# A change to a kernel

A Trainium2 kernel in Tile. Each change is traced through the code before it is run; then its result is given, and at the end why.

## The inputs

From the reference program:

~~~python
D_MODEL = 1024
BATCH = 1
SEQ = 256
DEPTH = 2
N_MIXERS = 3
GDN_DK = 128
GDN_DV = 128
GDN_HEADS = D_MODEL // GDN_DK
GDN_CONV = 4
GDN_CHUNK = 64
GDN_QK = GDN_HEADS * GDN_DK
GDN_V = GDN_HEADS * GDN_DV
GDN_IN = 2 * GDN_QK + 2 * GDN_V + 2 * GDN_HEADS
MOBA_DH = 128
MOBA_HEADS = D_MODEL // MOBA_DH
MOBA_BLOCK = 256
MOBA_TOPK = 3
MOBA_QBLOCK = 16
ROPE_THETA = 500000.0
ROPE_DIMS = MOBA_DH // 4
RET_DK = 256
RET_DV = 512
RET_HEADS = D_MODEL // RET_DK
RET_CHUNK = 128
XPOS_BASE = 10000.0
D_FF = ((8 * D_MODEL + 3 * 256 - 1) // (3 * 256)) * 256
DEEPNORM_ALPHA = (2 * DEPTH) ** 0.25
DEEPNORM_BETA = (8 * DEPTH) ** -0.25
LN_EPS = 1e-5
NORM_EPS = 1e-6
NEG_INF = -1e30
F32 = jnp.float32
kernel_name = 'hybrid_gdn_moba_retention_deepnorm'
_drawn_inputs = setup_inputs
def setup_inputs(seed: int = 0) -> dict:
    key = jax.random.key(seed)
    ks = jax.random.split(key, 24)
    n_a = len(range(0, DEPTH, N_MIXERS))
    n_b = len(range(1, DEPTH, N_MIXERS))
    n_c = len(range(2, DEPTH, N_MIXERS))
    def dense(k, shape, fan_in, gain=1.0):
        return jax.random.normal(k, shape, F32) * (gain * fan_in ** -0.5)
    def gain(k, shape):
        return 1.0 + 0.02 * jax.random.normal(k, shape, F32)
    x = jax.random.normal(ks[0], (BATCH, SEQ, D_MODEL), F32)
    a_w_in = dense(ks[1], (n_a, D_MODEL, GDN_IN), D_MODEL)
    a_conv = dense(ks[2], (n_a, GDN_CONV, 2 * GDN_QK + GDN_V), GDN_CONV)
    a_a_log = jnp.log(jax.random.uniform(ks[3], (n_a, GDN_HEADS), F32, 1.0, 16.0))
    dt = jnp.exp(jax.random.uniform(ks[4], (n_a, GDN_HEADS), F32, math.log(1e-3), math.log(1e-1)))
    a_dt_bias = dt + jnp.log(-jnp.expm1(-dt))
    a_norm_g = gain(ks[5], (n_a, GDN_DV))
    a_w_out = dense(ks[6], (n_a, GDN_V, D_MODEL), GDN_V, DEEPNORM_BETA)
    b_w_qkv = dense(ks[7], (n_b, D_MODEL, 3 * MOBA_HEADS * MOBA_DH), D_MODEL)
    b_w_out = dense(ks[8], (n_b, MOBA_HEADS * MOBA_DH, D_MODEL), MOBA_HEADS * MOBA_DH, DEEPNORM_BETA)
    c_w_in = dense(ks[9], (n_c, D_MODEL, 2 * RET_HEADS * RET_DK + 2 * RET_HEADS * RET_DV), D_MODEL)
    c_gn_g = gain(ks[10], (n_c, RET_HEADS * RET_DV))
    c_w_out = dense(ks[11], (n_c, RET_HEADS * RET_DV, D_MODEL), RET_HEADS * RET_DV, DEEPNORM_BETA)
    f_w13 = dense(ks[12], (DEPTH, D_MODEL, 2 * D_FF), D_MODEL)
    f_w2 = dense(ks[13], (DEPTH, D_FF, D_MODEL), D_FF, DEEPNORM_BETA)
    ln1_g = gain(ks[14], (DEPTH, D_MODEL))
    ln1_b = 0.02 * jax.random.normal(ks[15], (DEPTH, D_MODEL), F32)
    ln2_g = gain(ks[16], (DEPTH, D_MODEL))
    ln2_b = 0.02 * jax.random.normal(ks[17], (DEPTH, D_MODEL), F32)
    return {'x': x, 'a_w_in': a_w_in, 'a_conv': a_conv, 'a_a_log': a_a_log, 'a_dt_bias': a_dt_bias,
            'a_norm_g': a_norm_g, 'a_w_out': a_w_out, 'b_w_qkv': b_w_qkv, 'b_w_out': b_w_out,
            'c_w_in': c_w_in, 'c_gn_g': c_gn_g, 'c_w_out': c_w_out, 'f_w13': f_w13, 'f_w2': f_w2,
            'ln1_g': ln1_g, 'ln1_b': ln1_b, 'ln2_g': ln2_g, 'ln2_b': ln2_b}
def setup_inputs(seed=0):
    import zlib
    import numpy as np
    out = dict(_drawn_inputs(seed))
    spreads = {}
    factors = {'a_norm_g': 21.988}
    for name, (base, spread) in spreads.items():
        noise = np.random.default_rng([zlib.crc32(name.encode()), seed]).standard_normal(out[name].shape)
        drawn = base * np.exp(spread * noise) if base else spread * noise
        out[name] = jnp.asarray(drawn.astype(out[name].dtype))
    for name, factor in factors.items():
        out[name] = (out[name] * factor).astype(out[name].dtype)
    return out
~~~

## The kernel

This version passes the check below.

~~~python
import math
from contextlib import ExitStack
import numpy as np
import concourse.bass as bass
import concourse.tile as tile
from concourse import mybir
from concourse._compat import with_exitstack
F32 = mybir.dt.float32
F32R = mybir.dt.float32r
AF = mybir.ActivationFunctionType
OP = mybir.AluOpType
AX = mybir.AxisListType
P = 128
D = 1024
SEQ = 256
NT = SEQ // P
KT = D // P
H = 8
HC = 2 * H
DFF = 2816
NFF = DFF // P
ALPHA = 4.0 ** 0.25
SCALE = 128.0 ** -0.5
NEG = -1e30
WCOLS = 2048
NB8 = 9
DEBUG = True
NT2 = 6
NRAW = 3
NHL = 4
NPIECE = 4
NCHUNK = 102
LN_W0 = 2
LN_W1 = 1
@with_exitstack
def trunk_kernel(ctx: ExitStack, tc: tile.TileContext, xT, xtok, wst, wgate, conv, alog, dtb,
                 normg, lnp, lnpT, rope, out):
    nc = tc.nc
    cst = ctx.enter_context(tc.tile_pool(name="cst", bufs=1))
    wp = ctx.enter_context(tc.tile_pool(name="wp", bufs=1))
    big = ctx.enter_context(tc.tile_pool(name="big", bufs=1))
    wk = ctx.enter_context(tc.tile_pool(name="wk", bufs=2))
    psum = ctx.enter_context(tc.tile_pool(name="psum", bufs=1, space=bass.MemoryType.PSUM))
    dram = ctx.enter_context(tc.tile_pool(name="dram", bufs=1, space=bass.MemoryType.DRAM))
    ctx.enter_context(tc.manual_schedule())
    def b8(name, shape, dtype=F32):
        return big.tile(shape, dtype, tag="b8", name=name, bufs=NB8)
    def t2(name, shape=(P, 512)):
        return wk.tile(list(shape), F32, tag="t2", name=name, bufs=NT2)
    def bank(tag, name):
        return psum.tile([P, 512], F32, tag=tag, name=name, bufs=4)
    def quad(tag, name):
        return bank(tag, name).rearrange("p (a b) -> p a b", a=4)
    def act(out_, in_, func=AF.Copy, **kw):
        nc.scalar.activation(out_, in_, func, **kw)
    def tt(out_, a, b, op):
        nc.vector.tensor_tensor(out_, a, b, op=op)
    def stt(out_, a, s, b, op0, op1, **kw):
        nc.vector.scalar_tensor_tensor(out_, a, s, b, op0=op0, op1=op1, **kw)
    def split(hi, lo, src):
        act(hi, src)
        tt(lo, src, hi.bitcast(F32), OP.subtract)
    class Stream:
        def __init__(self):
            self.raw, self.hi, self.lo = {}, {}, {}
            self.loaded = self.piece = self.freed = 0
        def load(self):
            i = self.loaded
            self.loaded += 1
            self.raw[i] = wp.tile([P, WCOLS], F32, tag="raw", name=f"raw{i}", bufs=NRAW)
            n = 4 if i < 1 else 1
            w = WCOLS // n
            for s in range(n):
                nc.sync.dma_start(self.raw[i][:, s * w:(s + 1) * w], wst[i, :, s * w:(s + 1) * w])
        def step(self, n):
            while n:
                i, s = divmod(self.piece, NPIECE)
                if i >= NCHUNK or i >= self.freed + NHL:
                    return
                while self.loaded < NCHUNK and self.loaded <= i:
                    self.load()
                if s == 0:
                    self.hi[i] = wp.tile([P, WCOLS], F32R, tag="hi", name=f"hi{i}", bufs=NHL)
                    self.lo[i] = wp.tile([P, WCOLS], F32R, tag="lo", name=f"lo{i}", bufs=NHL)
                w = WCOLS // NPIECE
                c = slice(s * w, (s + 1) * w)
                split(self.hi[i][:, c], self.lo[i][:, c], self.raw[i][:, c])
                self.piece += 1
                n -= 1
                if s == NPIECE - 1:
                    del self.raw[i]
                    while self.loaded < NCHUNK and self.loaded <= i + NRAW:
                        self.load()
        def get(self, i):
            while self.piece < (i + 1) * NPIECE:
                assert i < self.freed + NHL, (i, self.freed)
                self.step(1)
            return self.hi[i], self.lo[i]
        def free(self, n=1):
            for _ in range(n):
                del self.hi[self.freed], self.lo[self.freed]
                self.freed += 1
    ws = Stream()
    threads = []
    def spawn(gen, wait=0):
        threads.append([gen, wait])
    ticks = [0]
    def DBG(*a):
        if DEBUG:
            print(ticks[0], *a)
    def tick():
        ticks[0] += 1
        ws.step(2)
        for t in list(threads):
            t[1] -= 1
            while t[1] <= 0:
                try:
                    t[1] += next(t[0])
                except StopIteration:
                    threads.remove(t)
                    break
    done = set()
    def until(*names):
        n = 0
        while not done.issuperset(names):
            tick()
            n += 1
        if n:
            DBG(f"until {names}: {n} idle ticks")
    def drain():
        while threads:
            tick()
    def proj_w(ps, chunk, f, nf):
        w = nf * P
        hi, lo = (c.rearrange("p (k c) -> p k c", c=w) for c in chunk)
        c = slice(f * P, (f + 1) * P)
        n = 0
        for k in range(KT):
            for a, b in ((hi, xTh), (hi, xTl), (lo, xTh)):
                nc.tensor.matmul(ps, a[:, k, c], b[:, k], start=(n == 0), stop=(n == 3 * KT - 1))
                n += 1
            if k % 4 == 3:
                tick()
    def proj_x(ps, chunks, t):
        ts = slice(t * P, (t + 1) * P)
        n = 0
        for j, ch in enumerate(chunks):
            hi, lo = (c.rearrange("p (k c) -> p k c", c=512) for c in ch)
            for k in range(4):
                for a, b in ((xTh, hi), (xTl, hi), (xTh, lo)):
                    nc.tensor.matmul(ps, a[:, 4 * j + k, ts], b[:, k], start=(n == 0), stop=(n == 3 * KT - 1))
                    n += 1
                if k % 2 == 1:
                    tick()
    def acc_out(acc, ot, chunk, k, t, first, last):
        ts = slice(t * P, (t + 1) * P)
        hi, lo = (c.rearrange("p (k c) -> p k c", c=D) for c in chunk)
        oh, ol = ot
        for n in range(2):
            c = slice(n * 512, (n + 1) * 512)
            nc.tensor.matmul(acc[t][n], oh[:, ts], hi[:, k, c], start=first, stop=False)
            nc.tensor.matmul(acc[t][n], ol[:, ts], hi[:, k, c], start=False, stop=False)
            nc.tensor.matmul(acc[t][n], oh[:, ts], lo[:, k, c], start=False, stop=last)
        tick()
    def layer_norm(t, acc, hres, gb, hnew, yy, row, outp=None):
        y = yy[:, t]
        mv = wk.tile([P, 8], F32, tag="lnmv", name=f"lnmv{row}{t}", bufs=4)
        st = wk.tile([P, 2, 6], F32, tag="lnst", name=f"lnst{row}{t}", bufs=2)
        for n in range(2):
            c = slice(n * 512, (n + 1) * 512)
            stt(y[:, c], hres[:, t, c], ALPHA, acc[t][n], OP.mult, OP.add)
            nc.vector.bn_stats(st[:, n], y[:, c])
        nc.vector.bn_aggr(mv[:, 0:2], st)
        nc.vector.tensor_scalar(mv[:, 2:3], mv[:, 1:2], 1e-5, None, op0=OP.add)
        nc.gpsimd.tensor_tensor(mv[:, 3:4], mv[:, 2:3], nhalf[:, 0:1], op=OP.pow)
        stt(mv[:, 4:5], mv[:, 0:1], -1.0, mv[:, 3:4], OP.mult, OP.mult)
        if outp is not None:
            for n in range(2):
                c = slice(n * 512, (n + 1) * 512)
                act(y[:, c], y[:, c], AF.Identity, scale=mv[:, 3:4], bias=mv[:, 4:5])
                tt(y[:, c], y[:, c], gb[:, 0, c], OP.mult)
                tt(hnew[:, t, c], y[:, c], gb[:, 1, c], OP.add)
                nc.sync.dma_start(outp[t * P:(t + 1) * P, c], hnew[:, t, c])
            return
        ts = slice(t * P, (t + 1) * P)
        yield LN_W0
        for n in range(2):
            c = slice(n * 512, (n + 1) * 512)
            act(y[:, c], y[:, c], AF.Identity, scale=mv[:, 3:4], bias=mv[:, 4:5])
        yield LN_W1
        for n in range(2):
            ps = quad("P", f"lnT{row}{t}{n}")
            for j in range(4):
                nc.tensor.transpose(ps[:, j], y[:, n * 512 + j * P:n * 512 + (j + 1) * P], ident)
            xf = t2(f"lnx{row}{t}{n}").rearrange("p (a b) -> p a b", a=4)
            for j in range(4):
                k = 4 * n + j
                g, b = gbT[:, row, 0, k:k + 1], gbT[:, row, 1, k:k + 1]
                if j % 2:
                    act(xf[:, j], ps[:, j], AF.Identity, scale=g, bias=b)
                else:
                    nc.vector.tensor_scalar(xf[:, j], ps[:, j], g, b, op0=OP.mult, op1=OP.add)
            split(xTh[:, 4 * n:4 * n + 4, ts], xTl[:, 4 * n:4 * n + 4, ts], xf)
        done.add(("x", row, t))
        nc.gpsimd.tensor_tensor(hnew[:, t], y, gb[:, 0], op=OP.mult)
        nc.gpsimd.tensor_tensor(hnew[:, t], hnew[:, t], gb[:, 1], op=OP.add)
    def load_gb(row):
        gb = b8(f"gb{row}", [P, 2, D])
        nc.scalar.dma_start(gb.rearrange("p a b -> p (a b)"),
                            bass.AP(tensor=lnp.tensor, offset=lnp.offset + 2 * row * D, ap=[[0, P], [1, 2 * D]]))
        return gb
    def new_acc(name):
        return [[bank("A", f"{name}{t}{n}") for n in range(2)] for t in range(2)]
    ws.load()
    xraw = b8("xraw", [P, KT, SEQ])
    for s in range(4):
        nc.scalar.dma_start(xraw[:, 2 * s:2 * s + 2], xT[:, 2 * s:2 * s + 2])
    wg = cst.tile([P, KT, 16], F32, name="wg")
    nc.scalar.dma_start(wg, wgate)
    cw = cst.tile([P, 24, 4], F32, name="cw")
    nc.scalar.dma_start(cw, conv)
    al = cst.tile([P, 2, H], F32, name="al")
    nc.scalar.dma_start(al[:, 0], bass.AP(tensor=alog.tensor, offset=alog.offset, ap=[[0, P], [1, H]]))
    nc.scalar.dma_start(al[:, 1], bass.AP(tensor=dtb.tensor, offset=dtb.offset, ap=[[0, P], [1, H]]))
    ng = cst.tile([P, 1], F32, name="ng")
    nc.scalar.dma_start(ng, normg)
    rp = cst.tile([32, 2, SEQ], F32, name="rp")
    nc.scalar.dma_start(rp, rope)
    gbT = cst.tile([P, 4, 2, KT], F32, name="gbT")
    nc.scalar.dma_start(gbT, lnpT)
    ones = cst.tile([P, P], F32, name="ones")
    nc.gpsimd.memset(ones, 1.0)
    ident = cst.tile([P, P], F32, name="ident")
    nc.gpsimd.affine_select(ident, ones, pattern=[[-1, P]], compare_op=OP.is_equal, fill=0.0, base=0,
                            channel_multiplier=1)
    upper = cst.tile([P, P], F32, name="upper")
    nc.gpsimd.affine_select(upper, ones, pattern=[[1, P]], compare_op=OP.is_ge, fill=0.0, base=0,
                            channel_multiplier=-1)
    cmask = cst.tile([P, 2 * P], F32, name="cmask")
    nc.gpsimd.memset(cmask, 0.0)
    nc.gpsimd.affine_select(cmask[:, P:], cmask[:, P:], pattern=[[-1, P]], compare_op=OP.is_ge, fill=NEG,
                            base=0, channel_multiplier=1)
    m16T = cst.tile([P, P], F32, name="m16T")
    nc.gpsimd.memset(m16T, 0.0)
    for b in range(4):
        nc.gpsimd.memset(m16T[32 * b:32 * b + 16, 32 * b + 16:32 * b + 32], 1.0)
    mask16 = cst.tile([P, P], F32, name="mask16")
    phalf = cst.tile([P, HC], F32, name="phalf")
    nc.gpsimd.memset(phalf, 0.5)
    nhalf = cst.tile([P, HC], F32, name="nhalf")
    nc.gpsimd.memset(nhalf, -0.5)
    xTh = big.tile([P, KT, SEQ], F32R, tag="xTh", name="xTh", bufs=1)
    xTl = big.tile([P, KT, SEQ], F32R, tag="xTl", name="xTl", bufs=1)
    for s in range(4):
        split(xTh[:, 2 * s:2 * s + 2], xTl[:, 2 * s:2 * s + 2], xraw[:, 2 * s:2 * s + 2])
        ws.step(1)
    stage = cst.tile([P, 2, H, 2], F32, name="stage")
    beta, gc = stage[:, 0], stage[:, 1]
    e2 = cst.tile([P, H, 2], F32, name="e2")
    e2f = e2.rearrange("p h c -> p (h c)")
    bB = cst.tile([P, 16], F32, name="bB")
    big_t = {}
    X = b8("X", [P, HC, P])
    V = b8("V", [P, HC, P])
    xB = cst.tile([P, 16, 16], F32, name="xB")
    def gates():
        pg = bank("A", "pgate")
        for k in range(KT):
            nc.tensor.matmul(pg[:16, :SEQ], wg[:, k], xraw[:, k], start=(k == 0), stop=(k == KT - 1))
        gsb = cst.tile([16, SEQ], F32, name="gsb")
        nc.vector.tensor_copy(gsb, pg[:16, :SEQ])
        yield 1
        pg2 = bank("A", "pgate2")
        for c in range(2):
            nc.tensor.transpose(pg2[:, 16 * c:16 * c + 16], gsb[:, c * P:(c + 1) * P], ident[:16, :16])
        nc.tensor.transpose(pg2[:, 128:256], m16T, ident)
        nc.vector.tensor_copy(mask16, pg2[:, 128:256])
        ba = cst.tile([P, 2, H, 2], F32, name="ba")
        nc.vector.tensor_copy(ba, pg2[:, :32].rearrange("p (c s h) -> p s h c", c=2, s=2))
        gt = cst.tile([P, 5, H, 2], F32, name="gt")
        act(gt[:, 0], ba[:, 0], AF.Exp, scale=-1.0)
        xa = gt[:, 1]
        tt(xa, ba[:, 1], al[:, 1, :, None].to_broadcast([P, H, 2]), OP.add)
        act(gt[:, 2], xa, AF.Abs)
        act(gt[:, 2], gt[:, 2], AF.Exp, scale=-1.0)
        ea = cst.tile([P, H], F32, name="ea")
        act(ea, al[:, 0], AF.Exp)
        nc.vector.tensor_scalar(gt[:, 0], gt[:, 0], 1.0, None, op0=OP.add)
        nc.vector.reciprocal(beta, gt[:, 0])
        nc.vector.tensor_scalar(gt[:, 3], gt[:, 2], 2.0, None, op0=OP.add)
        nc.vector.reciprocal(gt[:, 3], gt[:, 3])
        tt(gt[:, 2], gt[:, 2], gt[:, 3], OP.mult)
        tt(gt[:, 3], gt[:, 2], gt[:, 2], OP.mult)
        nc.vector.tensor_scalar(gt[:, 4], gt[:, 3], 1.0 / 15, 1.0 / 13, op0=OP.mult, op1=OP.add)
        for m in (11, 9, 7, 5, 3, 1):
            tt(gt[:, 4], gt[:, 4], gt[:, 3], OP.mult)
            nc.vector.tensor_scalar(gt[:, 4], gt[:, 4], 1.0 / m, None, op0=OP.add)
        stt(gt[:, 4], gt[:, 4], 2.0, gt[:, 2], OP.mult, OP.mult)
        stt(gt[:, 4], xa, 0.0, gt[:, 4], OP.max, OP.add)
        gg = cst.tile([P, H, 2], F32, name="gg")
        stt(gg, gt[:, 4], -1.0, ea[:, :, None].to_broadcast([P, H, 2]), OP.mult, OP.mult)
        yield 3
        ggf = gg.rearrange("p h c -> p (h c)")
        pc = bank("A", "pcum")
        nc.tensor.matmul(pc[:, 0:16], upper, ggf, start=True, stop=True)
        nc.tensor.matmul(pc[:, 16:32], ones, ggf, start=True, stop=True)
        nc.vector.tensor_copy(gc, pc[:, 0:16].rearrange("p (h c) -> p h c", c=2))
        tt(e2, pc[:, 16:32].rearrange("p (h c) -> p h c", c=2), gc, OP.subtract)
        act(e2, e2, AF.Exp)
        done.add("e2")
        yield 1
        pst = bank("A", "pstage")
        nc.tensor.transpose(pst[:32, :P], stage.rearrange("p a h c -> p (a h c)"), ident)
        stT = cst.tile([32, P], F32, name="stT")
        nc.vector.tensor_copy(stT, pst[:32, :P])
        d1 = dram.tile([32, P], F32, name="d1")
        nc.gpsimd.dma_start(d1, stT)
        grow = big_t["grow"] = b8("grow", [P, HC, P])
        nc.gpsimd.dma_start(grow.rearrange("p a b -> p (a b)"),
                            bass.AP(tensor=d1.tensor, offset=d1.offset + 16 * P, ap=[[0, P], [1, HC * P]]))
        for b in range(8):
            nc.gpsimd.dma_start(bB[16 * b:16 * b + 16], bass.AP(tensor=d1.tensor, offset=d1.offset + 16 * b,
                                                               ap=[[P, 16], [1, 16]]))
        dT = big_t["dT"] = b8("dT", [P, HC, P])
        gcb = gc.rearrange("p h c -> p (h c)")[:, :, None]
        nc.gpsimd.tensor_tensor(dT, grow, gcb.to_broadcast([P, HC, P]), op=OP.subtract)
        nc.gpsimd.affine_select(dT, dT, pattern=[[0, HC], [1, P]], compare_op=OP.is_ge, fill=NEG, base=0,
                                channel_multiplier=-1)
        yield 5
        act(dT, dT, AF.Exp)
        act(grow, grow, AF.Exp)
        done.add("decay")
        for t in (X, V, xB):
            nc.gpsimd.memset(t, 0.0)
    def conv_silu(dst, ps, ft0, name):
        y = t2(f"cy{name}", (P, 2, SEQ))
        for f in range(2):
            act(y[:, f], ps[:, f], AF.Copy, scale=cw[:, ft0 + f, 3:4])
        for f in range(2):
            w = cw[:, ft0 + f]
            for s in (1, 2, 3):
                stt(y[:, f, s:], ps[:, f, :SEQ - s], w[:, 3 - s:4 - s], y[:, f, s:], OP.mult, OP.add)
        act(dst, y, AF.Silu)
    def to_tokens(src, name):
        ps = quad("A", f"pt{name}")
        for i in range(4):
            nc.tensor.transpose(ps[:, i], src[:, i // 2, (i % 2) * P:(i % 2 + 1) * P], ident)
        return ps
    def sumsq(ps, ss, j, name):
        for i in range(4):
            sq = wk.tile([P, P], F32, tag="sq", name=f"sq{name}{i}")
            act(sq, ps[:, i], AF.Square, accum_out=ss[:, 4 * j + i:4 * j + i + 1])
    kT = b8("kT", [P, H, SEQ])
    ssk = cst.tile([P, HC], F32, name="ssk")
    ssq = cst.tile([P, HC], F32, name="ssq")
    nk = cst.tile([P, HC], F32, name="nk")
    eq = cst.tile([P, HC], F32, name="eq")
    kd0 = cst.tile([P, H, P], F32, name="kd0")
    dG = dram.tile([8, HC, 16, 16], F32, name="dG")
    def keys(j, ps):
        conv_silu(kT[:, 2 * j:2 * j + 2], ps, 8 + 2 * j, f"k{j}")
        yield 4
        while "e2" not in done:
            yield 1
        pt = to_tokens(kT[:, 2 * j:2 * j + 2], f"k{j}")
        sumsq(pt, ssk, j, f"k{j}")
        for i in range(2):
            act(kd0[:, 2 * j + i], pt[:, 2 * i], scale=e2f[:, 4 * j + 2 * i:4 * j + 2 * i + 1])
        while "decay" not in done:
            yield 1
        if j == 0:
            big_t["gdT"] = b8("gdT", [P, HC, P])
        pg = quad("A", f"gram{j}")
        for i in range(4):
            kc = kT[:, 2 * j + i // 2, (i % 2) * P:(i % 2 + 1) * P]
            nc.tensor.matmul(pg[:, i], kc, kc, start=True, stop=True)
        gdT = big_t["gdT"]
        tt(gdT[:, 4 * j:4 * j + 4], pg, big_t["dT"][:, 4 * j:4 * j + 4], OP.mult)
        if j == 3:
            for b in range(8):
                q = nc.gpsimd if b % 2 else nc.sync
                q.dma_start(dG[b].rearrange("a j i -> j a i"), gdT[16 * b:16 * b + 16, :, 16 * b:16 * b + 16])
            spawn(inverse(), 5)
    def inverse():
        DBG("inverse")
        gdT = big_t["gdT"]
        nc.vector.tensor_scalar(nk, ssk, 1e-6, None, op0=OP.add)
        nc.gpsimd.tensor_tensor(nk, nk, phalf, op=OP.pow)
        done.add("nk")
        gB = cst.tile([P, 16, 16], F32, name="gB")
        nc.sync.dma_start(gB.rearrange("p a b -> p (a b)"),
                          bass.AP(tensor=dG.tensor, offset=dG.offset, ap=[[256, P], [1, 256]]))
        yield 3
        xBT = cst.tile([P, 16, 16], F32, name="xBT")
        cB = cst.tile([P, 2, 16], F32, name="cB")
        diag = gB.rearrange("p a b -> p (a b)")[:, 0:256:17]
        nc.vector.tensor_scalar(cB[:, 0], diag, 1e-6, None, op0=OP.add)
        nc.vector.reciprocal(cB[:, 0], cB[:, 0])
        tt(cB[:, 0], cB[:, 0], bB, OP.mult)
        nc.vector.tensor_scalar(cB[:, 1], cB[:, 0], -1.0, None, op0=OP.mult)
        tt(gB, gB, cB[:, 1, None, :].to_broadcast([P, 16, 16]), OP.mult)
        nc.vector.tensor_copy(xB.rearrange("p a b -> p (a b)")[:, 0:256:17], cB[:, 0])
        tB = cst.tile([P, 256], F32, name="tB")
        for i in range(1, 16):
            t3 = tB[:, :i * i].rearrange("p (a b) -> p a b", a=i)
            tt(t3, xB[:, :i, :i].rearrange("p j c -> p c j"), gB[:, None, :i, i].to_broadcast([P, i, i]), OP.mult)
            nc.vector.tensor_reduce(xB[:, i, :i], t3, axis=AX.X, op=OP.add)
            if i % 4 == 3:
                yield 1
        nc.vector.tensor_copy(xBT, xB.rearrange("p a b -> p b a"))
        yield 1
        dX = dram.tile([8, HC, 16, 16], F32, name="dX")
        dXT = dram.tile([8, HC, 16, 16], F32, name="dXT")
        for q, d, s in ((nc.sync, dX, xB), (nc.gpsimd, dXT, xBT)):
            q.dma_start(bass.AP(tensor=d.tensor, offset=d.offset, ap=[[256, P], [1, 256]]),
                        s.rearrange("p a b -> p (a b)"))
        yield 2
        for q, d, dst in ((nc.sync, dX, X), (nc.gpsimd, dXT, V)):
            for b in range(8):
                r = slice(16 * b, 16 * b + 16)
                q.dma_start(dst[r, :, r], d[b].rearrange("a i c -> i a c"))
        yield 4
        DBG("doubling")
        for lv in (16, 32, 64):
            ys = {}
            for j in range(4):
                s = slice(4 * j, 4 * j + 4)
                py = mm4("A", f"py{lv}{j}", gdT[:, s], X[:, s])
                ys[j] = t2(f"ys{lv}{j}", (P, 4, P))
                if lv == 16:
                    tt(ys[j], py, mask16[:, None, :].to_broadcast([P, 4, P]), OP.mult)
                else:
                    act(ys[j], py)
                if j % 2:
                    yield 1
            for j in range(4):
                s = slice(4 * j, 4 * j + 4)
                if lv == 64:
                    pz = mm4("A", f"pz{lv}{j}", ys[j], V[:, s])
                    act(V[0:64, s, 64:128], pz[0:64, :, 64:128], scale=-1.0)
                else:
                    pz = mm4("A", f"pz{lv}{j}", V[:, s], ys[j])
                    if lv == 16:
                        tt(X[:, s], X[:, s], pz, OP.subtract)
                    else:
                        for b in (0, 64):
                            nc.vector.tensor_scalar(X[b + 32:b + 64, s, b:b + 32], pz[b + 32:b + 64, :, b:b + 32],
                                                    -1.0, None, op0=OP.mult)
                if j % 2:
                    yield 1
            if lv == 64:
                break
            for j in range(4):
                s = slice(4 * j, 4 * j + 4)
                pv = quad("A", f"pv{lv}{j}")
                for i in range(4):
                    nc.tensor.transpose(pv[:, i], X[:, 4 * j + i], ident)
                act(V[:, s], pv)
                if j % 2:
                    yield 1
        spawn(core(0), 2)
        spawn(core(1), 3)
    def mm4(tag, name, lhs, rhs):
        ps = quad(tag, name)
        for i in range(4):
            nc.tensor.matmul(ps[:, i], lhs[:, i], rhs[:, i], start=True, stop=True)
        return ps
    def queries(j, ps):
        if j == 0:
            big_t["qT"] = b8("qT", [P, H, SEQ])
            big_t["aT"] = b8("aT", [P, HC, P])
        qT, aT, dT, grow = (big_t[n] for n in ("qT", "aT", "dT", "grow"))
        conv_silu(qT[:, 2 * j:2 * j + 2], ps, 2 * j, f"q{j}")
        yield 4
        sumsq(to_tokens(qT[:, 2 * j:2 * j + 2], f"q{j}"), ssq, j, f"q{j}")
        pa = quad("A", f"pa{j}")
        for i in range(4):
            c = slice((i % 2) * P, (i % 2 + 1) * P)
            nc.tensor.matmul(pa[:, i], kT[:, 2 * j + i // 2, c], qT[:, 2 * j + i // 2, c], start=True, stop=True)
        tt(aT[:, 4 * j:4 * j + 4], pa, dT[:, 4 * j:4 * j + 4], OP.mult)
        if j == 3:
            yield 1
            g1 = grow.rearrange("p (h c) t -> p h c t", c=2)[:, :, 1]
            nc.gpsimd.tensor_tensor(kT[:, :, P:], kT[:, :, P:], g1, op=OP.mult)
            nc.gpsimd.tensor_tensor(qT[:, :, P:], qT[:, :, P:], g1, op=OP.mult)
            nc.vector.tensor_scalar(eq, ssq, 1e-6, 128.0 * 1e-6, op0=OP.add, op1=OP.mult)
    def values(j, ps):
        if j == 0:
            big_t["nv"] = b8("nv", [P, HC, P])
        vt = t2(f"vt{j}", (P, 2, SEQ))
        conv_silu(vt, ps, 16 + 2 * j, f"v{j}")
        yield 4
        while "nk" not in done:
            yield 1
        pt = to_tokens(vt, f"v{j}")
        for i in range(4):
            act(big_t["nv"][:, 4 * j + i], pt[:, i], scale=nk[:, 4 * j + i:4 * j + i + 1])
    ms = cst.tile([P, 3, 2, H], F32, name="ms")
    eqv = eq.rearrange("p (h c) -> p c h", c=2)
    oT = {}
    def core(G):
        hs = slice(4 * G, 4 * G + 4)
        Vv, Av, nvv = (t.rearrange("p (h c) t -> p c h t", c=2) for t in (V, big_t["aT"], big_t["nv"]))
        k1, q1 = kT[:, hs, P:], big_t["qT"][:, hs, P:]
        if "oc" not in big_t:
            big_t["oc"] = b8("oc", [P, 2, D])
        oc = big_t["oc"]
        def sb(name, ps):
            t = t2(f"{name}{G}", (P, 4, P))
            act(t, ps)
            return t
        def fin(c, ps):
            o = oc[:, c, 512 * G:512 * G + 512].rearrange("p (h d) -> p h d", h=4)
            nc.vector.tensor_copy(o, ps)
            for i in range(4):
                sq = wk.tile([P, P], F32, tag="sq", name=f"so{G}{c}{i}")
                act(sq, o[:, i], AF.Square, accum_out=ms[:, 0, c, 4 * G + i:4 * G + i + 1])
            stt(ms[:, 1, c, hs], ms[:, 0, c, hs], 1.0 / 128, eqv[:, c, hs], OP.mult, OP.add)
            nc.gpsimd.tensor_tensor(ms[:, 2, c, hs], ms[:, 1, c, hs], nhalf[:, :4], op=OP.pow)
        DBG("core", G)
        u0 = sb("u0", mm4("A", f"pu0{G}", Vv[:, 0, hs], nvv[:, 0, hs]))
        yield 2
        s1 = sb("s1", mm4("A", f"ps1{G}", kd0[:, hs], u0))
        po0 = mm4("A", f"po0{G}", Av[:, 0, hs], u0)
        yield 2
        pk = mm4("A", f"pk{G}", k1, s1)
        r1 = t2(f"r1{G}", (P, 4, P))
        tt(r1, nvv[:, 1, hs], pk, OP.subtract)
        fin(0, po0)
        yield 2
        u1 = sb("u1", mm4("A", f"pu1{G}", Vv[:, 1, hs], r1))
        yield 2
        po = quad("A", f"po1{G}")
        for i in range(4):
            nc.tensor.matmul(po[:, i], q1[:, i], s1[:, i], start=True, stop=False)
            nc.tensor.matmul(po[:, i], Av[:, 1, 4 * G + i], u1[:, i], start=False, stop=True)
        fin(1, po)
        done.add(f"core{G}")
    def gate_out(G, t, pz):
        if "oTh" not in oT:
            oT["oTh"] = b8("oTh", [P, KT, SEQ], F32R)
            oT["oTl"] = b8("oTl", [P, KT, SEQ], F32R)
        sz = t2(f"sz{G}{t}")
        act(sz, pz, AF.Silu)
        while f"core{G}" not in done:
            yield 1
        yield 1
        oc = big_t["oc"]
        for i in range(4):
            h = 4 * G + i
            o = oc[:, t, h * P:(h + 1) * P]
            stt(o, o, ms[:, 2, t, h:h + 1], sz[:, i * P:(i + 1) * P], OP.mult, OP.mult)
        yield 1
        po = quad("P", f"poT{G}{t}")
        for i in range(4):
            nc.tensor.transpose(po[:, i], oc[:, t, (4 * G + i) * P:(4 * G + i + 1) * P], ident)
        ts = slice(t * P, (t + 1) * P)
        oh = oT["oTh"][:, 4 * G:4 * G + 4, ts]
        act(oh, po, scale=ng[:, 0:1])
        stt(oT["oTl"][:, 4 * G:4 * G + 4, ts], po, ng[:, 0:1], oh.bitcast(F32), OP.mult, OP.subtract)
        for i in range(4):
            done.add(("wo", t, 4 * G + i))
    ci = 0
    for which in (keys, queries, values):
        for j in range(4):
            ch = ws.get(ci)
            ps = bank("P", f"pc{ci}").rearrange("p (a b) -> p a b", a=2)
            for f in range(2):
                proj_w(ps[:, f], ch, f, 2)
                if ci == 0 and f == 0:
                    spawn(gates())
            ws.free()
            ci += 1
            spawn(which(j, ps))
    for G in range(2):
        ch = [ws.get(ci + i) for i in range(2)]
        for t in range(2):
            pz = bank("P", f"pz{G}{t}")
            proj_x(pz, ch, t)
            spawn(gate_out(G, t, pz))
        ws.free(2)
        ci += 2
    xres = b8("xres", [P, 2, D])
    nc.sync.dma_start(xres, xtok)
    def out_proj_norm(ot, hres, row, order, name):
        nonlocal ci
        gb, hnew, yy = load_gb(row), b8(f"h{row}", [P, 2, D]), b8(f"y{row}", [P, 2, D])
        acc = new_acc(name)
        for t in range(2):
            for k in order:
                until((name, t, k))
                ch = ws.get(ci + k // 2)
                acc_out(acc, (ot[0][:, k], ot[1][:, k]), ch, k % 2, t, k == order[0], k == order[-1])
                if t == 1 and k % 2 == 1:
                    ws.free()
            spawn(layer_norm(t, acc, hres, gb, hnew, yy, row))
        ci += 4
        return hnew
    def ffn(li, hres, row, outp=None):
        nonlocal ci
        hts = {}
        def ht(f):
            if f // 4 not in hts:
                hts[f // 4] = b8(f"ht{li}_{f}", [P, 2, 4, SEQ], F32R)
            t = hts[f // 4]
            return t[:, 0, f % 4], t[:, 1, f % 4]
        def first(t, pg, pu):
            sg = t2(f"sg{li}{t}")
            act(sg, pg, AF.Silu)
            yield 1
            tt(sg, sg, pu, OP.mult)
            yield 2
            ps = quad("P", f"pt{li}{t}")
            for j in range(4):
                nc.tensor.transpose(ps[:, j], sg[:, j * P:(j + 1) * P], ident)
            ts = slice(t * P, (t + 1) * P)
            split(hts[0][:, 0, :, ts], hts[0][:, 1, :, ts], ps)
            for j in range(4):
                done.add((f"ht{li}", t, j))
        def act_mul(f, ps):
            sg = t2(f"sgw{li}{f}", (P, SEQ))
            act(sg, ps[:, 0], AF.Silu)
            tt(sg, sg, ps[:, 1], OP.mult)
            yield 1
            split(*ht(f), sg)
            for t in range(2):
                done.add((f"ht{li}", t, f))
        ht(0)
        for t in range(2):
            until(("x", 2 * li, t))
            pg = bank("P", f"pg{li}{t}")
            proj_x(pg, [ws.get(ci), ws.get(ci + 1)], t)
            if t == 1:
                ws.free(2)
            pu = bank("P", f"pu{li}{t}")
            proj_x(pu, [ws.get(ci + 2), ws.get(ci + 3)], t)
            spawn(first(t, pg, pu))
        ws.free(2)
        ci += 4
        acc = new_acc(f"acc{li}")
        def ff(f):
            nonlocal ci
            ch = ws.get(ci)
            ps = bank("P", f"pf{li}{f}").rearrange("p (a b) -> p a b", a=2)
            for j in range(2):
                proj_w(ps[:, j], ch, j, 2)
            ws.free()
            ci += 1
            spawn(act_mul(f, ps))
        for p in range(7):
            ff(4 + 2 * p)
            ff(5 + 2 * p)
            ch = ws.get(ci)
            for k in range(2):
                for t in range(2):
                    until((f"ht{li}", t, 2 * p + k))
                    acc_out(acc, ht(2 * p + k), ch, k, t, p == 0 and k == 0, False)
            ws.free()
            ci += 1
        for f in range(18, 22):
            ff(f)
        gb, hnew, yy = load_gb(row), b8(f"h{row}", [P, 2, D]), b8(f"y{row}", [P, 2, D])
        for t in range(2):
            for f in range(14, 22):
                until((f"ht{li}", t, f))
                acc_out(acc, ht(f), ws.get(ci + (f - 14) // 2), f % 2, t, False, f == 21)
                if t == 1 and f % 2 == 1:
                    ws.free()
            spawn(layer_norm(t, acc, hres, gb, hnew, yy, row, outp=outp))
        ci += 4
        return hnew
    h1 = out_proj_norm((oT["oTh"], oT["oTl"]), xres, 0, list(range(KT)), "wo")
    h2 = ffn(0, h1, 1)
    vv = b8("vv", [P, 2, D])
    for t in range(2):
        for G in range(2):
            until(("x", 1, t))
            pv = bank("P", f"pv{t}{G}")
            proj_x(pv, [ws.get(ci + 2 * G), ws.get(ci + 2 * G + 1)], t)
            act(vv[:, t, 512 * G:512 * G + 512], pv)
            if t == 1:
                ws.free(2)
    ci += 4
    aTh = b8("aTh", [P, KT, SEQ], F32R)
    aTl = b8("aTl", [P, KT, SEQ], F32R)
    def attention(h, ps):
        qk = t2(f"qk{h}", (P, 2, SEQ))
        act(qk, ps)
        sw = t2(f"sw{h}", (32, 2, SEQ))
        nc.gpsimd.dma_start(sw[0:16], qk[16:32])
        nc.gpsimd.dma_start(sw[16:32], qk[0:16])
        tt(qk[0:32], qk[0:32], rp[:, 0, None, :].to_broadcast([32, 2, SEQ]), OP.mult)
        yield 3
        tt(sw, sw, rp[:, 1, None, :].to_broadcast([32, 2, SEQ]), OP.mult)
        tt(qk[0:32], qk[0:32], sw, OP.add)
        yield 2
        sc = bank("A", f"sc{h}")
        nc.tensor.matmul(sc[:, 0:128], qk[:, 0, 0:P], qk[:, 1, 0:P], start=True, stop=True)
        nc.tensor.matmul(sc[:, 128:384], qk[:, 0, P:], qk[:, 1], start=True, stop=True)
        pm = t2(f"pm{h}", (P, 384))
        mx = wk.tile([P, 8], F32, tag="mx", name=f"mx{h}", bufs=4)
        for n, (c, m) in enumerate(((slice(0, 128), cmask[:, P:]), (slice(128, 384), cmask))):
            nc.vector.tensor_tensor_reduce(pm[:, c], sc[:, c], m, 1.0, 0.0, OP.add, OP.max, mx[:, n:n + 1])
        nc.vector.tensor_scalar(mx[:, 2:4], mx[:, 0:2], -SCALE, None, op0=OP.mult)
        for n, c in enumerate((slice(0, 128), slice(128, 384))):
            act(pm[:, c], pm[:, c], AF.Exp, bias=mx[:, 2 + n:3 + n], scale=SCALE, accum_out=mx[:, 4 + n:5 + n])
        yield 1
        nc.vector.reciprocal(mx[:, 6:8], mx[:, 4:6])
        for n, c in enumerate((slice(0, 128), slice(128, 384))):
            nc.vector.tensor_scalar(pm[:, c], pm[:, c], mx[:, 6 + n:7 + n], None, op0=OP.mult)
        yield 1
        pt = bank("A", f"pT{h}")
        for i in range(3):
            nc.tensor.transpose(pt[:, i * P:(i + 1) * P], pm[:, i * P:(i + 1) * P], ident)
        pT = t2(f"pT{h}", (P, 384))
        act(pT, pt[:, :384])
        yield 1
        po = bank("A", f"po{h}")
        hd = slice(h * P, (h + 1) * P)
        nc.tensor.matmul(po[:, :256], vv[:, 0, hd], pT[:, 0:256], start=True, stop=False)
        nc.tensor.matmul(po[:, 128:256], vv[:, 1, hd], pT[:, 256:384], start=False, stop=True)
        split(aTh[:, h], aTl[:, h], po[:, :256])
        for t in range(2):
            done.add(("bo", t, h))
    for h in range(H):
        ch = ws.get(ci)
        ps = bank("P", f"pqk{h}").rearrange("p (a b) -> p a b", a=2)
        for j in range(2):
            proj_w(ps[:, j], ch, j, 2)
        ws.free()
        ci += 1
        spawn(attention(h, ps))
    h3 = out_proj_norm((aTh, aTl), h2, 2, list(range(KT)), "bo")
    ffn(1, h3, 3, outp=out)
    drain()
def _kchunk(w, c0, cols):
    k = w.shape[0] // P
    return w[:, c0:c0 + cols].reshape(k, P, cols).transpose(1, 0, 2).reshape(P, k * cols)
def _weights(i):
    w = i["a_w_in"][0]
    ch = []
    for base in (1024, 0, 2048):
        ch += [_kchunk(w, base + 256 * j, 256) for j in range(4)]
    for g in range(2):
        ch += [_kchunk(w[512 * s:512 * s + 512], 3072 + 512 * g, 512) for s in range(2)]
    ch += [_kchunk(i["a_w_out"][0][256 * j:256 * j + 256], 0, D) for j in range(4)]
    def ffn(l):
        w13, w2 = i["f_w13"][l], i["f_w2"][l]
        c = []
        for base in (0, DFF):
            c += [_kchunk(w13[512 * s:512 * s + 512], base, 512) for s in range(2)]
        def ff(f):
            gu = np.concatenate([w13[:, f * P:(f + 1) * P], w13[:, DFF + f * P:DFF + (f + 1) * P]], 1)
            return _kchunk(gu, 0, 256)
        def dn(p):
            return _kchunk(w2[256 * p:256 * p + 256], 0, D)
        for p in range(7):
            c += [ff(4 + 2 * p), ff(5 + 2 * p), dn(p)]
        c += [ff(f) for f in range(18, 22)]
        c += [dn(p) for p in range(7, 11)]
        return c
    ch += ffn(0)
    w = i["b_w_qkv"][0]
    for g in range(2):
        ch += [_kchunk(w[512 * s:512 * s + 512], 2048 + 512 * g, 512) for s in range(2)]
    for h in range(H):
        ch.append(_kchunk(np.concatenate([w[:, h * P:(h + 1) * P], w[:, D + h * P:D + (h + 1) * P]], 1), 0, 256))
    ch += [_kchunk(i["b_w_out"][0][256 * j:256 * j + 256], 0, D) for j in range(4)]
    ch += ffn(1)
    return np.ascontiguousarray(np.stack(ch))
def _rope():
    half = 16
    inv = np.power(np.float32(500000.0), -np.arange(half, dtype=np.float32) / np.float32(half)).astype(np.float32)
    ang = np.arange(SEQ, dtype=np.float32)[None, :] * inv[:, None]
    c, s = np.cos(ang).astype(np.float32), np.sin(ang).astype(np.float32)
    return np.ascontiguousarray(np.stack([np.concatenate([c, c], 0), np.concatenate([-s, s], 0)], 1))
def kernel(**inputs):
    import concourse.bacc as bacc
    from concourse.bass_utils import run_bass_kernel_spmd
    i = {k: np.asarray(v) for k, v in inputs.items()}
    x = i["x"][0]
    lnp = np.stack([i[f"ln{m}_{s}"][l] for l in range(2) for m in (1, 2) for s in "gb"])
    arrays = {
        "xT": x.T.reshape(KT, P, SEQ).transpose(1, 0, 2),
        "xtok": x.reshape(2, P, D).transpose(1, 0, 2),
        "wst": _weights(i),
        "wgate": i["a_w_in"][0][:, 4096:].reshape(KT, P, 16).transpose(1, 0, 2),
        "conv": i["a_conv"][0].reshape(4, 24, P).transpose(2, 1, 0),
        "alog": i["a_a_log"],
        "dtb": i["a_dt_bias"],
        "normg": i["a_norm_g"].reshape(P, 1),
        "lnp": lnp,
        "lnpT": lnp.reshape(4, 2, KT, P).transpose(3, 0, 1, 2),
        "rope": _rope(),
    }
    arrays = {k: np.ascontiguousarray(v) for k, v in arrays.items()}
    nc = bacc.Bacc("TRN2", target_bir_lowering=False, num_devices=1)
    args = [nc.dram_tensor(k, v.shape, F32, kind="ExternalInput").ap() for k, v in arrays.items()]
    out = nc.dram_tensor("out_0_dram", (SEQ, D), F32, kind="ExternalOutput").ap()
    with tile.TileContext(nc) as tc:
        trunk_kernel(tc, *args, out)
    r = run_bass_kernel_spmd(nc, [arrays], core_ids=[0])
    return r.results[0]["out_0_dram"].reshape(1, SEQ, D)
~~~

## The check

Each version is built for the chip and then run in the instruction-level simulator with its race detector on. The run must end, and the outputs must be finite and agree with the reference within bounds. A version can fail by a data race, a semaphore race, a deadlock, NaN or inf, wrong values, a read of memory that it has not written, or a refusal by the build. The simulator fills memory that was never written with NaN and refuses most reads of bytes that still belong to an earlier tile. Tile gives a tile its slot at its first write; tiles of one tag take their slots in the order in which the code first writes them, while other ready work may be reordered; a deadlock over slots is found when the kernel is built.

## Change 1, to the kernel above

~~~diff
--- before.py
+++ after.py
@@ -30,8 +30,8 @@
 NHL = 4
 NPIECE = 4
 NCHUNK = 102
-LN_W0 = 2
-LN_W1 = 1
+LN_W0 = 3
+LN_W1 = 3
 @with_exitstack
 def trunk_kernel(ctx: ExitStack, tc: tile.TileContext, xT, xtok, wst, wgate, conv, alog, dtb,
                  normg, lnp, lnpT, rope, out):
@@ -68,10 +68,13 @@
             i = self.loaded
             self.loaded += 1
             self.raw[i] = wp.tile([P, WCOLS], F32, tag="raw", name=f"raw{i}", bufs=NRAW)
-            n = 4 if i < 1 else 1
-            w = WCOLS // n
-            for s in range(n):
-                nc.sync.dma_start(self.raw[i][:, s * w:(s + 1) * w], wst[i, :, s * w:(s + 1) * w])
+            nc.sync.dma_start(self.raw[i], wst[i])
+        def first(self, s):
+            if s == 0:
+                self.loaded = 1
+                self.raw[0] = wp.tile([P, WCOLS], F32, tag="raw", name="raw0", bufs=NRAW)
+            c = slice(s * WCOLS // 4, (s + 1) * WCOLS // 4)
+            nc.sync.dma_start(self.raw[0][:, c], wst[0, :, c])
         def step(self, n):
             while n:
                 i, s = divmod(self.piece, NPIECE)
@@ -110,7 +113,7 @@
             print(ticks[0], *a)
     def tick():
         ticks[0] += 1
-        ws.step(2)
+        ws.step(1)
         for t in list(threads):
             t[1] -= 1
             while t[1] <= 0:
@@ -162,27 +165,32 @@
             nc.tensor.matmul(acc[t][n], ol[:, ts], hi[:, k, c], start=False, stop=False)
             nc.tensor.matmul(acc[t][n], oh[:, ts], lo[:, k, c], start=False, stop=last)
         tick()
-    def layer_norm(t, acc, hres, gb, hnew, yy, row, outp=None):
+    lnt = {}
+    def layer_norm(t, acc, hres, row, outp=None):
+        if t == 0:
+            lnt[row] = load_gb(row), b8(f"h{row}", [P, 2, D]), b8(f"y{row}", [P, 2, D])
+        gb, hnew, yy = lnt[row]
         y = yy[:, t]
         mv = wk.tile([P, 8], F32, tag="lnmv", name=f"lnmv{row}{t}", bufs=4)
         st = wk.tile([P, 2, 6], F32, tag="lnst", name=f"lnst{row}{t}", bufs=2)
         for n in range(2):
             c = slice(n * 512, (n + 1) * 512)
-            stt(y[:, c], hres[:, t, c], ALPHA, acc[t][n], OP.mult, OP.add)
+            stt(y[:, c], (lnt[hres][1] if hres in lnt else xres)[:, t, c], ALPHA, acc[t][n], OP.mult, OP.add)
             nc.vector.bn_stats(st[:, n], y[:, c])
         nc.vector.bn_aggr(mv[:, 0:2], st)
         nc.vector.tensor_scalar(mv[:, 2:3], mv[:, 1:2], 1e-5, None, op0=OP.add)
         nc.gpsimd.tensor_tensor(mv[:, 3:4], mv[:, 2:3], nhalf[:, 0:1], op=OP.pow)
-        stt(mv[:, 4:5], mv[:, 0:1], -1.0, mv[:, 3:4], OP.mult, OP.mult)
         if outp is not None:
             for n in range(2):
                 c = slice(n * 512, (n + 1) * 512)
-                act(y[:, c], y[:, c], AF.Identity, scale=mv[:, 3:4], bias=mv[:, 4:5])
-                tt(y[:, c], y[:, c], gb[:, 0, c], OP.mult)
-                tt(hnew[:, t, c], y[:, c], gb[:, 1, c], OP.add)
+                stt(y[:, c], y[:, c], mv[:, 0:1], gb[:, 0, c], OP.subtract, OP.mult)
+            for n in range(2):
+                c = slice(n * 512, (n + 1) * 512)
+                stt(hnew[:, t, c], y[:, c], mv[:, 3:4], gb[:, 1, c], OP.mult, OP.add)
                 nc.sync.dma_start(outp[t * P:(t + 1) * P, c], hnew[:, t, c])
             return
         ts = slice(t * P, (t + 1) * P)
+        stt(mv[:, 4:5], mv[:, 0:1], -1.0, mv[:, 3:4], OP.mult, OP.mult)
         yield LN_W0
         for n in range(2):
             c = slice(n * 512, (n + 1) * 512)
@@ -211,23 +219,25 @@
         return gb
     def new_acc(name):
         return [[bank("A", f"{name}{t}{n}") for n in range(2)] for t in range(2)]
-    ws.load()
     xraw = b8("xraw", [P, KT, SEQ])
     for s in range(4):
-        nc.scalar.dma_start(xraw[:, 2 * s:2 * s + 2], xT[:, 2 * s:2 * s + 2])
+        nc.sync.dma_start(xraw[:, 2 * s:2 * s + 2], xT[:, 2 * s:2 * s + 2])
+        ws.first(s)
     wg = cst.tile([P, KT, 16], F32, name="wg")
-    nc.scalar.dma_start(wg, wgate)
+    nc.sync.dma_start(wg, wgate)
+    ws.load()
+    al = cst.tile([P, 2, H], F32, name="al")
+    nc.sync.dma_start(al[:, 0], bass.AP(tensor=alog.tensor, offset=alog.offset, ap=[[0, P], [1, H]]))
+    nc.sync.dma_start(al[:, 1], bass.AP(tensor=dtb.tensor, offset=dtb.offset, ap=[[0, P], [1, H]]))
     cw = cst.tile([P, 24, 4], F32, name="cw")
-    nc.scalar.dma_start(cw, conv)
-    al = cst.tile([P, 2, H], F32, name="al")
-    nc.scalar.dma_start(al[:, 0], bass.AP(tensor=alog.tensor, offset=alog.offset, ap=[[0, P], [1, H]]))
-    nc.scalar.dma_start(al[:, 1], bass.AP(tensor=dtb.tensor, offset=dtb.offset, ap=[[0, P], [1, H]]))
+    nc.sync.dma_start(cw, conv)
+    ws.load()
     ng = cst.tile([P, 1], F32, name="ng")
-    nc.scalar.dma_start(ng, normg)
+    nc.sync.dma_start(ng, normg)
     rp = cst.tile([32, 2, SEQ], F32, name="rp")
-    nc.scalar.dma_start(rp, rope)
+    nc.sync.dma_start(rp, rope)
     gbT = cst.tile([P, 4, 2, KT], F32, name="gbT")
-    nc.scalar.dma_start(gbT, lnpT)
+    nc.sync.dma_start(gbT, lnpT)
     ones = cst.tile([P, P], F32, name="ones")
     nc.gpsimd.memset(ones, 1.0)
     ident = cst.tile([P, P], F32, name="ident")
@@ -299,7 +309,7 @@
         stt(gt[:, 4], xa, 0.0, gt[:, 4], OP.max, OP.add)
         gg = cst.tile([P, H, 2], F32, name="gg")
         stt(gg, gt[:, 4], -1.0, ea[:, :, None].to_broadcast([P, H, 2]), OP.mult, OP.mult)
-        yield 3
+        yield 5
         ggf = gg.rearrange("p h c -> p (h c)")
         pc = bank("A", "pcum")
         nc.tensor.matmul(pc[:, 0:16], upper, ggf, start=True, stop=True)
@@ -326,7 +336,7 @@
         nc.gpsimd.tensor_tensor(dT, grow, gcb.to_broadcast([P, HC, P]), op=OP.subtract)
         nc.gpsimd.affine_select(dT, dT, pattern=[[0, HC], [1, P]], compare_op=OP.is_ge, fill=NEG, base=0,
                                 channel_multiplier=-1)
-        yield 5
+        yield 7
         act(dT, dT, AF.Exp)
         act(grow, grow, AF.Exp)
         done.add("decay")
@@ -423,6 +433,7 @@
         DBG("doubling")
         for lv in (16, 32, 64):
             ys = {}
+            yield 1
             for j in range(4):
                 s = slice(4 * j, 4 * j + 4)
                 py = mm4("A", f"py{lv}{j}", gdT[:, s], X[:, s])
@@ -431,8 +442,7 @@
                     tt(ys[j], py, mask16[:, None, :].to_broadcast([P, 4, P]), OP.mult)
                 else:
                     act(ys[j], py)
-                if j % 2:
-                    yield 1
+            yield 1
             for j in range(4):
                 s = slice(4 * j, 4 * j + 4)
                 if lv == 64:
@@ -446,18 +456,15 @@
                         for b in (0, 64):
                             nc.vector.tensor_scalar(X[b + 32:b + 64, s, b:b + 32], pz[b + 32:b + 64, :, b:b + 32],
                                                     -1.0, None, op0=OP.mult)
-                if j % 2:
-                    yield 1
             if lv == 64:
                 break
+            yield 1
             for j in range(4):
                 s = slice(4 * j, 4 * j + 4)
                 pv = quad("A", f"pv{lv}{j}")
                 for i in range(4):
                     nc.tensor.transpose(pv[:, i], X[:, 4 * j + i], ident)
                 act(V[:, s], pv)
-                if j % 2:
-                    yield 1
         spawn(core(0), 2)
         spawn(core(1), 3)
     def mm4(tag, name, lhs, rhs):
@@ -495,6 +502,7 @@
         pt = to_tokens(vt, f"v{j}")
         for i in range(4):
             act(big_t["nv"][:, 4 * j + i], pt[:, i], scale=nk[:, 4 * j + i:4 * j + i + 1])
+        done.add(("nv", j))
     ms = cst.tile([P, 3, 2, H], F32, name="ms")
     eqv = eq.rearrange("p (h c) -> p c h", c=2)
     oT = {}
@@ -517,6 +525,8 @@
                 act(sq, o[:, i], AF.Square, accum_out=ms[:, 0, c, 4 * G + i:4 * G + i + 1])
             stt(ms[:, 1, c, hs], ms[:, 0, c, hs], 1.0 / 128, eqv[:, c, hs], OP.mult, OP.add)
             nc.gpsimd.tensor_tensor(ms[:, 2, c, hs], ms[:, 1, c, hs], nhalf[:, :4], op=OP.pow)
+        while not done.issuperset((("nv", 2 * G), ("nv", 2 * G + 1))):
+            yield 1
         DBG("core", G)
         u0 = sb("u0", mm4("A", f"pu0{G}", Vv[:, 0, hs], nvv[:, 0, hs]))
         yield 2
@@ -584,7 +594,6 @@
     nc.sync.dma_start(xres, xtok)
     def out_proj_norm(ot, hres, row, order, name):
         nonlocal ci
-        gb, hnew, yy = load_gb(row), b8(f"h{row}", [P, 2, D]), b8(f"y{row}", [P, 2, D])
         acc = new_acc(name)
         for t in range(2):
             for k in order:
@@ -593,9 +602,8 @@
                 acc_out(acc, (ot[0][:, k], ot[1][:, k]), ch, k % 2, t, k == order[0], k == order[-1])
                 if t == 1 and k % 2 == 1:
                     ws.free()
-            spawn(layer_norm(t, acc, hres, gb, hnew, yy, row))
+            spawn(layer_norm(t, acc, hres, row))
         ci += 4
-        return hnew
     def ffn(li, hres, row, outp=None):
         nonlocal ci
         hts = {}
@@ -659,18 +667,16 @@
             ci += 1
         for f in range(18, 22):
             ff(f)
-        gb, hnew, yy = load_gb(row), b8(f"h{row}", [P, 2, D]), b8(f"y{row}", [P, 2, D])
         for t in range(2):
             for f in range(14, 22):
                 until((f"ht{li}", t, f))
                 acc_out(acc, ht(f), ws.get(ci + (f - 14) // 2), f % 2, t, False, f == 21)
                 if t == 1 and f % 2 == 1:
                     ws.free()
-            spawn(layer_norm(t, acc, hres, gb, hnew, yy, row, outp=outp))
+            spawn(layer_norm(t, acc, hres, row, outp=outp))
         ci += 4
-        return hnew
-    h1 = out_proj_norm((oT["oTh"], oT["oTl"]), xres, 0, list(range(KT)), "wo")
-    h2 = ffn(0, h1, 1)
+    out_proj_norm((oT["oTh"], oT["oTl"]), None, 0, list(range(KT)), "wo")
+    ffn(0, 0, 1)
     vv = b8("vv", [P, 2, D])
     for t in range(2):
         for G in range(2):
@@ -684,37 +690,37 @@
     aTh = b8("aTh", [P, KT, SEQ], F32R)
     aTl = b8("aTl", [P, KT, SEQ], F32R)
     def attention(h, ps):
-        qk = t2(f"qk{h}", (P, 2, SEQ))
+        w = b8(f"at{h}", [P, 4, 512])
+        qk, sw = (w[:, i].rearrange("p (a b) -> p a b", a=2) for i in range(2))
+        sw = sw[0:32]
+        pm, pT = w[:, 2, :384], w[:, 3, :384]
         act(qk, ps)
-        sw = t2(f"sw{h}", (32, 2, SEQ))
-        nc.gpsimd.dma_start(sw[0:16], qk[16:32])
-        nc.gpsimd.dma_start(sw[16:32], qk[0:16])
+        nc.sync.dma_start(sw[0:16], qk[16:32])
+        nc.sync.dma_start(sw[16:32], qk[0:16])
         tt(qk[0:32], qk[0:32], rp[:, 0, None, :].to_broadcast([32, 2, SEQ]), OP.mult)
-        yield 3
+        yield 4
         tt(sw, sw, rp[:, 1, None, :].to_broadcast([32, 2, SEQ]), OP.mult)
         tt(qk[0:32], qk[0:32], sw, OP.add)
-        yield 2
+        yield 3
         sc = bank("A", f"sc{h}")
         nc.tensor.matmul(sc[:, 0:128], qk[:, 0, 0:P], qk[:, 1, 0:P], start=True, stop=True)
         nc.tensor.matmul(sc[:, 128:384], qk[:, 0, P:], qk[:, 1], start=True, stop=True)
-        pm = t2(f"pm{h}", (P, 384))
         mx = wk.tile([P, 8], F32, tag="mx", name=f"mx{h}", bufs=4)
         for n, (c, m) in enumerate(((slice(0, 128), cmask[:, P:]), (slice(128, 384), cmask))):
             nc.vector.tensor_tensor_reduce(pm[:, c], sc[:, c], m, 1.0, 0.0, OP.add, OP.max, mx[:, n:n + 1])
         nc.vector.tensor_scalar(mx[:, 2:4], mx[:, 0:2], -SCALE, None, op0=OP.mult)
         for n, c in enumerate((slice(0, 128), slice(128, 384))):
             act(pm[:, c], pm[:, c], AF.Exp, bias=mx[:, 2 + n:3 + n], scale=SCALE, accum_out=mx[:, 4 + n:5 + n])
-        yield 1
+        yield 2
         nc.vector.reciprocal(mx[:, 6:8], mx[:, 4:6])
         for n, c in enumerate((slice(0, 128), slice(128, 384))):
             nc.vector.tensor_scalar(pm[:, c], pm[:, c], mx[:, 6 + n:7 + n], None, op0=OP.mult)
-        yield 1
+        yield 2
         pt = bank("A", f"pT{h}")
         for i in range(3):
             nc.tensor.transpose(pt[:, i * P:(i + 1) * P], pm[:, i * P:(i + 1) * P], ident)
-        pT = t2(f"pT{h}", (P, 384))
         act(pT, pt[:, :384])
-        yield 1
+        yield 2
         po = bank("A", f"po{h}")
         hd = slice(h * P, (h + 1) * P)
         nc.tensor.matmul(po[:, :256], vv[:, 0, hd], pT[:, 0:256], start=True, stop=False)
@@ -730,8 +736,8 @@
         ws.free()
         ci += 1
         spawn(attention(h, ps))
-    h3 = out_proj_norm((aTh, aTl), h2, 2, list(range(KT)), "bo")
-    ffn(1, h3, 3, outp=out)
+    out_proj_norm((aTh, aTl), 1, 2, list(range(KT)), "bo")
+    ffn(1, 2, 3, outp=out)
     drain()
 def _kchunk(w, c0, cols):
     k = w.shape[0] // P
~~~

### Trace

1. Hunks in order.
 - `LN_W0`/`LN_W1`: 2,1 become 3,3, the thread waits in `layer_norm`.
 - `load` issues one DMA. New `first(s)` loads quarter s of `raw0`. Tag `raw`, 3 slots.
 - `tick` calls `ws.step(1)`. Tags `hi`, `lo`.
 - `layer_norm` makes gb, h, y itself at t == 0 and keeps them in `lnt[row]`; `hres` is a key; the final-row arithmetic is reordered. Tag `b8`, 9 slots.
 - Start-up DMAs move to `nc.sync`, with two `ws.load()`.
 - `gates` yields 5 and 7.
 - Doubling yields between phases rather than inside them. Tags `t2` (6 slots), `A` (4 banks).
 - `values` adds `("nv", j)`; `core` waits for two of them.
 - `out_proj_norm` and `ffn` lose their gb/h/y allocations and returns.
 - `attention` puts qk, sw, pm, pT into one `b8` tile, moves two DMAs to sync and has longer yields.

2. Stream start. `first(0)` sets `loaded = 1` and makes `raw0`; quarters 0..3 cover columns 0:512 to 1536:2048. The two `ws.load()` take i=1 and i=2, filling three slots. The start loop calls `ws.step(1)` four times, so the fourth has i=0, s=3, deletes `raw[0]` and loads i=3. Its predecessor's four splits are already emitted. Three raw tiles are live at most.

3. Does `step(1)` starve `get`? `get` loops `self.step(1)` until `piece` reaches (i+1)*4, so it catches up. The assert needs i < freed+4. The worst users are `out_proj_norm`, the `ffn` head and tail, and the `vv` loop, which ask for ci+3 with freed = ci. That holds, and `free` still follows the last matmul of each chunk.

4. Tick times. A thread spawned with wait 0 reaches -1 at its next tick, so its first yield of n resumes n-1 ticks later, and a first yield of 1 resumes at once. Each of the 12 conv chunks takes 4 ticks (48 in all), each `proj_x` 4 (64 in all). `gates`, spawned after tick 2, does its first two parts at tick 3, e2 at 8, grow/dT at 9, decay and the X, V, xB memsets at 16. Keys j first runs at 4j+5 and reaches the e2 test at 4j+8. Keys 0 at tick 8 comes after `gates` in the list, so e2 is set. Grams run at 16, 16, 16 and 20. `inverse` starts at 25, X and V are loaded at 35, and doubling begins at 39.

5. New doubling phases: py at 40, 43, 46; pz at 41, 44, 47; pv at 42, 45. Is any operand order changed? All four py come before all four pz, and those before all four pv, as before. Cores are spawned at 47: core 0 starts at 49, core 1 first at 50.

6. Could four live `ys` plus other `t2` tiles exceed 6? `vt` of values j lives from 37+4j to 40+4j. At 40, vt0 plus four ys is 5; at 43, vt1 plus four is 5; at 46, vt2 plus four is 5. At 41 the `inverse` thread, earlier in the list, finishes its pz reads before values 1 writes `cy` and `vt`. The conv tiles of other ticks never fall in a py tick. The suspicion closes at 5 of 6.

7. Core wait. The nv stages land at 40, 44, 48, 52. Core 0 passes at 49. Core 1 stands before values 3 in the list, so it sees `("nv", 3)` at 53, not 52. Core 0 steps: 49, 51, 53, 55, 57. Core 1: 53, 55, 57, 59, 61. Could `sz` tiles, waiting for cores, fill `t2`? sz00 is written at 53 and read at 58; sz01 is written and read at 57; sz10 at 61; sz11 at 65. At 55 the live set when s1 of core 1 is written is s1 and u1 of core 0, u0 and s1 of core 1, and sz00: five. At 57 it is at most s1, r1, sz00, sz01. The core, moreover, always makes progress, since values 3 depends on neither.

8. `A` banks here. The py, pz and pv quads are evacuated right after they are written. Only po0 is held across a yield: 51 to 53 and 55 to 57. `new_acc` banks are first written after tick 64, when both cores are finished (61). No bank is needed behind an accumulator.

9. `b8` through the first layer. xraw's last read is at tick 3, before kT at 5. Live: kT, grow, dT, X, V, gdT by 16; qT, aT make 8 by 24. grow and dT end at 37, and nv at 40 makes 7. X and gdT end at 47, oc at 53 makes 6, oTh/oTl at 58 make 8. V, kT, qT, aT, nv end at 61 and xres is written after 64. The peak is 8 of 9.

10. Moved gb/h/y. Row 0's `layer_norm(0)` runs at 73; live are oTh, oTl, xres, then gb0, y0, h0. Does t=1 find `lnt[row]`? It is spawned eight ticks later, so the entry exists. Keys: None is not in `lnt`, so xres (defined before the first call) is used; 0, 1, 2 select h0, h1, h2, each written by the two gpsimd lines of both token halves in the previous norm. In an ffn tail, the old h, ht tiles 3 to 5, gb, y and the new h make 7.

11. Longer LN waits. With T the spawn tick of t=0, its pieces run at T+1, T+3, T+6 and those of t=1 at T+9, T+11, T+14. `until(("x", 2 * li, t))` guards `proj_x`. At T+14, P holds pg0, pu0 and one lnT quad; the second quad follows the first one's reads. That is 3 of 4. The vv loop has its own `until(("x", 1, t))`, and P is light there.

12. Final norm: `(y - mean) * g`, then `* rstd + b`. It equals the earlier formula up to rounding. mv[:, 0:1] is from `bn_aggr`, mv[:, 3:4] from the pow; all SBUF operands start at partition 0. mv[:, 4:5] is no longer read on this path, and is still written before `act` on the other.

13. Attention tile. `[P, 4, 512]` fp32 is 8 KiB, the b8 slot size, so space does not grow. qk is part 0, sw part 1 rows 0:32, pm part 2, pT part 3: disjoint. The DMAs write sw rows 0:16 and 16:32 before `tt(sw, sw, ...)` reads 0:32; `tt(qk[0:32], ...)` overwrites what the DMAs read, and Tile's access history adds that wait. Plain copies issued from SP are legal, and the Trainium skill, on DMA bandwidth and descriptors, makes the completion semaphore the ordering; Tile inserts it. Weight loads behind these copies wait only on earlier instructions, so no cycle forms.

14. How many `at` tiles at once? With heads starting at tick 0, head h writes at 4h+5 and steps at +3, +6, +8, +10, +12, ending at 4h+17. Head h+3 first writes at 4h+17, but head h is earlier in the list and finishes first. Three live, with h1, vv, aTh, aTl: 7 of 9. `mx` lives two ticks.

15. Does `bo` take A banks too early? At tick 32 acc[0][0] and acc[0][1] are taken while heads 4 to 7 still run. Each sc, pT, po bank is read before its thread yields, so one of the remaining two suffices. acc[1] is first written only after `("bo", 0, 7)`, when all heads are done.

16. Start-up DMAs on sync: wg is read at tick 3, al at 3, cw at 5, each with its DMA emitted earlier. None waits on a later instruction; the scalar queue keeps `load_gb`, whose slot is free by steps 10 and 14.

17. Weighing: no fault was met. The riskiest new access is the `b8` slot for `at{h}`, closed by the end of head h at 4h+17 preceding head h+3's `act(qk, ps)`; the next is the four `ys` beside `vt`, at 5 of 6. The forecast is that the version builds, runs to the end and agrees with the reference.

Verdict before the run: it passes the check (chance of passing: 88 in 100).

### Result

The version passed the check.

## Why change 1 passed

A near version read memory that it had not written, or went out of bounds:

~~~text
RuntimeError: Attempt to read data for sbuf tensor nv_1123 (id: 126) accessed memory that's potentially conflicting with
  - xraw_74 (line 47, id: 6)
~~~

From that version to this one:

~~~diff
--- before.py
+++ after.py
@@ -503,4 +503,5 @@
         for i in range(4):
             act(big_t["nv"][:, 4 * j + i], pt[:, i], scale=nk[:, 4 * j + i:4 * j + i + 1])
+        done.add(("nv", j))
     ms = cst.tile([P, 3, 2, H], F32, name="ms")
     eqv = eq.rearrange("p (h c) -> p c h", c=2)
@@ -525,4 +526,6 @@
             stt(ms[:, 1, c, hs], ms[:, 0, c, hs], 1.0 / 128, eqv[:, c, hs], OP.mult, OP.add)
             nc.gpsimd.tensor_tensor(ms[:, 2, c, hs], ms[:, 1, c, hs], nhalf[:, :4], op=OP.pow)
+        while not done.issuperset((("nv", 2 * G), ("nv", 2 * G + 1))):
+            yield 1
         DBG("core", G)
         u0 = sb("u0", mm4("A", f"pu0{G}", Vv[:, 0, hs], nvv[:, 0, hs]))
~~~

The easiest place to break was `core(1)`'s read of `nv`. The rule comes from the code and the message: a reader must be emitted after the writer of those bytes.

In the kernel before the change, doubling took two ticks per phase. By recount the cores were spawned at tick 55, so `core(1)` began at 58, after `values(3)` wrote `nv` at 52. One tick per phase moves the spawn to 47 and `core(1)` to 50. Its first `mm4`, on `nvv[:, 0, hs]` with G = 1, needs heads 4 to 7. Heads 6 and 7 come from `values(3)`, so at tick 50 they are unwritten.

`while not done.issuperset((("nv", 2 * G), ("nv", 2 * G + 1)))` waits for j = 2 and 3, set by `done.add(("nv", j))` after each group's four writes. `core(1)` therefore starts at 53.

The near version differs only in these lines, and its read of `nv_1123` met bytes of `xraw_74`. By first-write order `nv` is the tenth `b8` tile over nine slots, so it likely takes `xraw`'s slot. `core(1)` is likely the reader; the message does not name the instruction.

On a chip. No chip run of this version is shown, and a pass in the simulator leaves that open.

The trace in hindsight. Step 7 decided it: it puts the `nv` writes at 40, 44, 48 and 52 and holds `core(1)` until 53. Step 9 is false in "grow and dT end at 37": `dT` is last read at 36, by `queries(3)`; only `grow` reaches 37. It is also false in "X and gdT end at 47": their last read is the level-64 `py` at 46, since the `pz` at 47 reads `ys` and `V`. It is false too in "V, kT, qT, aT, nv end at 61": only `qT` and `aT` are read at 61, while `core(1)` last reads `kT` and `nv` at 57 and `V` at 59. None of these changes the peak of 8 of 9. Step 17 calls `at{h}` the riskiest access, but the near version's failing access is `nv`, and step 17 leaves it out. The pass settles, at the build, the slot counts for `b8`, `t2` and the banks, and, for the simulator, the moved DMAs.

To carry over. When yields that pace one generator are removed, recompute the tick of every tile it or its spawned threads read but another thread writes, and look for a `done` flag covering each group read.
